# Fetching and weighing of the last tokens' gathered expert activations spread over the rounds of the V stage, with per-slot semaphores and a later start of the row additions

A Trainium2 kernel in raw Bass, reviewed for correctness before it was run.

## The reference

~~~python
import jax, jax.numpy as jnp
from jax import lax
import numpy as np
D_MODEL = 1024
BATCH = 1
SEQ = 512
DEPTH = 2
CHUNK = 64
D_MIX = D_MODEL
D_CONV = D_MIX // 2
D_POOL = D_MIX - D_CONV
CONV_HEADS = 8
CONV_WIDTH = 31
POOL_WINDOWS = (2, 4, 8, 16)
N_POOL_GROUPS = len(POOL_WINDOWS)
POOL_GROUP = D_POOL // N_POOL_GROUPS
D_IN = 2 * D_CONV + D_POOL
PEER_HEADS = 8
N_KEYS = 128
N_EXPERTS = N_KEYS * N_KEYS
D_KEY = 256
D_HALF = D_KEY // 2
PEER_TOPK = 16
PEER_BLOCK = 128
EPS = 1e-6
kernel_name = "hybrid_conv_pool_peer_encoder"
def rmsnorm(x, g):
    xf = x.astype(jnp.float32)
    y = xf * lax.rsqrt(jnp.mean(xf * xf, axis=-1, keepdims=True) + EPS)
    return (y * g.astype(jnp.float32)).astype(x.dtype)
def modulate(h, shift, scale):
    return h * (1 + scale[:, None, :]) + shift[:, None, :]
def conv_mixer(z_val, z_gate, w_dw, b_dw, ln_g, ln_b):
    u = z_val * jax.nn.sigmoid(z_gate)
    y = lax.conv_general_dilated(
        u, w_dw[:, None, :], window_strides=(1,),
        padding=[(CONV_WIDTH - 1, 0)],
        dimension_numbers=("NWC", "WIO", "NWC"),
        feature_group_count=D_CONV) + b_dw
    yf = y.astype(jnp.float32)
    mu = jnp.mean(yf, axis=-1, keepdims=True)
    var = jnp.mean(jnp.square(yf - mu), axis=-1, keepdims=True)
    yn = (yf - mu) * lax.rsqrt(var + EPS) * ln_g.astype(jnp.float32) + ln_b.astype(jnp.float32)
    return jax.nn.silu(yn).astype(z_val.dtype)
def pool_mixer(z, w_grp, b_grp, scale):
    B, S, _ = z.shape
    zf = z.astype(jnp.float32)
    cs = jnp.cumsum(zf, axis=1)
    t1 = jnp.arange(1, S + 1, dtype=jnp.float32)[None, :, None]
    outs = []
    for g, w in enumerate(POOL_WINDOWS):
        sl = slice(g * POOL_GROUP, (g + 1) * POOL_GROUP)
        csg = cs[:, :, sl]
        lagged = jnp.pad(csg, ((0, 0), (w, 0), (0, 0)))[:, :S]
        cnt = jnp.minimum(t1, float(w))
        outs.append((csg - lagged) / cnt - zf[:, :, sl])
    p = jnp.concatenate(outs, axis=-1).astype(z.dtype).reshape(B, S, N_POOL_GROUPS, POOL_GROUP)
    y = jnp.einsum("bsgc,gcd->bsgd", p, w_grp) + b_grp
    return y.reshape(B, S, D_POOL) * scale
def peer(h, w_q, sub_keys, u_tab, v_tab):
    B, S, D = h.shape
    T = B * S
    hf = h.reshape(T, D)
    q = (hf @ w_q).reshape(T, PEER_HEADS, 2, D_HALF)
    s = jnp.einsum("thpd,hpkd->thpk", q, sub_keys).astype(jnp.float32)
    top_v, top_i = lax.top_k(s, PEER_TOPK)
    comb = (top_v[:, :, 0, :, None] + top_v[:, :, 1, None, :]).reshape(
        T, PEER_HEADS, PEER_TOPK * PEER_TOPK)
    best_v, best_j = lax.top_k(comb, PEER_TOPK)
    i1 = jnp.take_along_axis(top_i[:, :, 0], best_j // PEER_TOPK, axis=-1)
    i2 = jnp.take_along_axis(top_i[:, :, 1], best_j % PEER_TOPK, axis=-1)
    idx = (i1 * N_KEYS + i2).astype(jnp.int32)
    gate = jax.nn.softmax(best_v, axis=-1).astype(h.dtype)
    M = PEER_HEADS * PEER_TOPK
    nb = T // PEER_BLOCK
    xs = hf.reshape(nb, PEER_BLOCK, D)
    ids = idx.reshape(nb, PEER_BLOCK, M)
    gs = gate.reshape(nb, PEER_BLOCK, M)
    def block(args):
        xb, ib, gb = args
        a = jnp.einsum("tmd,td->tm", u_tab[ib], xb)
        wgt = gb * jax.nn.gelu(a, approximate=False)
        return jnp.einsum("tm,tmd->td", wgt, v_tab[ib])
    y = lax.map(block, (xs, ids, gs))
    return y.reshape(B, S, D)
def setup_inputs(seed: int = 0) -> dict:
    key = jax.random.key(seed)
    ks = jax.random.split(key, 24)
    f32 = jnp.float32
    D = D_MODEL
    def nrm(k, shape, scale):
        return jax.random.normal(k, shape, f32) * scale
    return {
        "x": nrm(ks[0], (BATCH, SEQ, D), 1.0),
        "c": nrm(ks[1], (BATCH, D), 1.0),
        "w_ada": nrm(ks[2], (DEPTH, D, 6 * D), 0.5 * D ** -0.5),
        "b_ada": nrm(ks[3], (DEPTH, 6 * D), 0.02),
        "norm1_g": 1.0 + nrm(ks[4], (DEPTH, D), 0.05),
        "norm2_g": 1.0 + nrm(ks[5], (DEPTH, D), 0.05),
        "w_in": nrm(ks[6], (DEPTH, D, D_IN), D ** -0.5),
        "w_out": nrm(ks[7], (DEPTH, D_MIX, D), D_MIX ** -0.5),
        "conv_w": nrm(ks[8], (DEPTH, CONV_WIDTH, D_CONV), CONV_WIDTH ** -0.5),
        "conv_b": nrm(ks[9], (DEPTH, D_CONV), 0.02),
        "conv_ln_g": 1.0 + nrm(ks[10], (DEPTH, D_CONV), 0.05),
        "conv_ln_b": nrm(ks[11], (DEPTH, D_CONV), 0.02),
        "pool_w": nrm(ks[12], (DEPTH, N_POOL_GROUPS, POOL_GROUP, POOL_GROUP), POOL_GROUP ** -0.5),
        "pool_b": nrm(ks[13], (DEPTH, N_POOL_GROUPS, POOL_GROUP), 0.02),
        "pool_scale": 1.0 + nrm(ks[14], (DEPTH, D_POOL), 0.1),
        "peer_wq": nrm(ks[15], (DEPTH, D, PEER_HEADS * D_KEY), D ** -0.5),
        "peer_keys": nrm(ks[16], (DEPTH, PEER_HEADS, 2, N_KEYS, D_HALF), D_HALF ** -0.5),
        "peer_u": nrm(ks[17], (DEPTH, N_EXPERTS, D), D ** -0.5),
        "peer_v": nrm(ks[18], (DEPTH, N_EXPERTS, D), (PEER_HEADS * PEER_TOPK) ** -0.5),
        "final_g": 1.0 + nrm(ks[19], (D,), 0.05),
    }
def reference(x, c, w_ada, b_ada, norm1_g, norm2_g, w_in, w_out, conv_w, conv_b,
              conv_ln_g, conv_ln_b, pool_w, pool_b, pool_scale, peer_wq, peer_keys,
              peer_u, peer_v, final_g):
    cond = jax.nn.silu(c)
    for l in range(DEPTH):
        mod = cond @ w_ada[l] + b_ada[l]
        sh1, sc1, g1, sh2, sc2, g2 = jnp.split(mod, 6, axis=-1)
        h = modulate(rmsnorm(x, norm1_g[l]), sh1, sc1)
        z = h @ w_in[l]
        ya = conv_mixer(z[..., :D_CONV], z[..., D_CONV:2 * D_CONV],
                        conv_w[l], conv_b[l], conv_ln_g[l], conv_ln_b[l])
        yb = pool_mixer(z[..., 2 * D_CONV:], pool_w[l], pool_b[l], pool_scale[l])
        mix = jnp.concatenate([ya, yb], axis=-1) @ w_out[l]
        x = x + g1[:, None, :] * mix
        h = modulate(rmsnorm(x, norm2_g[l]), sh2, sc2)
        x = x + g2[:, None, :] * peer(h, peer_wq[l], peer_keys[l], peer_u[l], peer_v[l])
    return rmsnorm(x, final_g)
_drawn_inputs = setup_inputs
def setup_inputs(seed=0):
    import zlib
    import numpy as np
    out = dict(_drawn_inputs(seed))
    spreads = {}
    factors = {'norm1_g': 3.355,
     'norm2_g': 8.0,
     'conv_b': 8.0,
     'conv_ln_g': 5.498,
     'conv_ln_b': 8.0,
     'pool_b': 8.0,
     'peer_wq': 2.858,
     'peer_keys': 2.828,
     'peer_u': 3.158,
     'peer_v': 2.842}
    for name, (base, spread) in spreads.items():
        noise = np.random.default_rng([zlib.crc32(name.encode()), seed]).standard_normal(out[name].shape)
        drawn = base * np.exp(spread * noise) if base else spread * noise
        out[name] = __import__('jax').numpy.asarray(drawn.astype(out[name].dtype))
    for name, factor in factors.items():
        out[name] = (out[name] * factor).astype(out[name].dtype)
    return out
~~~

## The kernel before

This version passed the check below.

Parts that the change does not touch are left out, as marked.

~~~python
from contextlib import ExitStack
import concourse.bass as bass
from concourse import mybir
ALU = mybir.AluOpType
ACT = mybir.ActivationFunctionType
AX_X = mybir.AxisListType.X
F32 = mybir.dt.float32
F32R = mybir.dt.float32r
F16 = mybir.dt.float16
U32 = mybir.dt.uint32
I32 = mybir.dt.int32
P = 128
LOWEST = -3.4028234e38
GATE_UP = 16384.0
COL_NORM1, COL_NORM2, COL_BADA = 0, 8, 16
COL_CONVB, COL_LNG, COL_LNB, COL_POOLB, COL_POOLS, COL_CONVW = 64, 68, 72, 76, 80, 84
def hybrid_encoder(nc, x_in, c_in, ada_t, win_t, wout_t, wq_t, u_t, v_t, keys_in, poolw_in, small_in,
                   finalg_in, ident_in, out):
    DEPTH, N_ADA = ada_t.shape[0], ada_t.shape[1]
    D = ada_t.shape[3]
    KC = D // P
    LAST = DEPTH - 1
    T = x_in.shape[2]
    N_WIN, N_WOUT, N_WQ, N_U, N_V = (w.shape[1] for w in (win_t, wout_t, wq_t, u_t, v_t))
    CONV = N_WIN // 3
    TAPS = 31
    WINDOWS = (2, 4, 8, 16)
    HEADS, TOPK = N_WQ // 2, 16
    SEGS = 2 * HEADS
    TT = T // P
    EPS = 1e-6
    RING = 4
    SHARED = 4
    PE_TAPS = TAPS + SHARED
    OWN_LOW = N_WIN + 2
    TAPS_PER_LOW = 6
    GATED_AT = {18: 1, 32: 2, 48: 3}
    EARLY_LATER = 4
    LATER_SLOTS = 4
    UPAD, ZPAD = TAPS - 1, max(WINDOWS)
    stages, base = {}, 0
    for name, n in (("win", N_WIN), ("wout", N_WOUT), ("wq", N_WQ), ("u", N_U), ("v", N_V)):
        assert n % RING == 0
        stages[name] = base
        base += n
    CHUNKS = base
    ROUNDS = CHUNKS // RING
    ADA_STEP = 2
    ADA_ROUNDS = N_ADA // ADA_STEP
    ADA_FIRST = 2 * KC
    LATER = N_ADA - ADA_FIRST
    RETRIEVING = 10 * N_U // 32
    OWN = 64
    TD = T - OWN
    PICKS = HEADS * TOPK
    PER_ROW = P // OWN
    TURNS = PICKS // PER_ROW
    ROWS = 3
    TOK = 8
    EARLY, LATE = RETRIEVING + 2 * RING, TD // TOK
    GTOK = 64
    GBLOCKS = TD // GTOK
    G_OF = [(GBLOCKS + 1) // 2, GBLOCKS // 2]
    ADD_FIRST = 6
    ADD_LAST = ADD_FIRST + TURNS // ROWS
    assert TURNS % ROWS == 1
    ADA_AT = 1
    GCH = GTOK // TOK
    PER_BANK = 512 // P
    ga_dram = nc.dram_tensor("ga_scratch", [N_U, P, T], F32, kind="Internal").ap()
    g_dram = nc.dram_tensor("g_scratch", [GBLOCKS, P, N_U, GTOK], F32, kind="Internal").ap()
    ctx = ExitStack()
    with ctx:
        def sb(name, shape, dt=F32):
            return ctx.enter_context(nc.sbuf_tensor(name, shape, dt))
        def sem(name):
            return ctx.enter_context(nc.semaphore(name))
        x = sb("x", [P, KC, T])
        h = sb("h", [P, KC, T])
        h_hi = sb("h_hi", [P, KC, T], F32R)
        h_lo = sb("h_lo", [P, KC, T], F32R)
        ring = sb("ring", [P, RING, KC * P])
        w_hi = sb("w_hi", [P, 2, KC * P], F32R)
        w_lo = sb("w_lo", [P, 2, KC * P], F32R)
        v_hi = sb("v_hi", [P, 2, T], F32R)
        v_lo = sb("v_lo", [P, 2, T], F32R)
        norm_tmp = sb("norm_tmp", [P, 4, T])
        scratch = sb("scratch", [P, 32 * T])
        u_pad = sb("u_pad", [P, CONV, UPAD + T])
        z_pad = sb("z_pad", [P, CONV, ZPAD + T])
        keys = sb("keys", [P, SEGS * P])
        small = sb("small", [P, COL_CONVW + CONV * TAPS])
        ones = sb("ones", [P, P])
        ident = sb("ident", [P, P])
        iota_b = sb("iota_b", [P, P], F16)
        iota_f = sb("iota_f", [P, 16])
        inv_count = sb("inv_count", [P, 16])
        cond = sb("cond", [P, D])
        finalg = sb("finalg", [P, KC])
        mod_sum = sb("mod_sum", [P, N_ADA])
        mod = sb("mod", [P, N_ADA])
        coef = sb("coef", [P, 2, KC])
        fold = sb("fold", [P, OWN])
# ... lines 104 to 127 left out
        v_rows = v_t.rearrange("l e p d -> (l e p) d")
        ga_cells = ga_dram.rearrange("e p t -> (e p t)").unsqueeze(1)
        u_flat, z_flat = (t[:, :, :].rearrange("p c t -> p (c t)") for t in (u_pad, z_pad))
        own_rows = [u_flat[:, 0:D], u_flat[:, D:2 * D], z_flat[:, 0:D]]
        picked = [z_flat[:, D + n * PICKS:D + (n + 1) * PICKS] for n in range(3)]
        i1_t, i2_t, ghi_t, glo_t = (keys[:, n * T:n * T + TD] for n in range(4))
        own_i, own_e, own_g, own_w = (keys[:, n * T + TD:(n + 1) * T] for n in range(4))
        keys_v = keys[:, :].rearrange("p (s k) -> p s k", k=P)
        hf = h[:, :, :].rearrange("p c t -> p (c t)")
        i1_f, i2_f, gate = (hf[:, n * T:(n + 1) * T].rearrange("p (a m) -> p a m", a=TT) for n in range(3))
        rest = hf[:, 3 * T:8 * T]
        vals = rest[:, 0:256].rearrange("p (s k) -> p s k", k=TOPK)
        idx_u = rest[:, 256:512].bitcast(U32).rearrange("p (s k) -> p s k", k=TOPK)
        idx_f = rest[:, 512:768].rearrange("p (s k) -> p s k", k=TOPK)
        best = rest[:, 768:896].rearrange("p (s k) -> p s k", k=TOPK)
        bj = rest[:, 896:1024].bitcast(U32)
        ja_u = rest[:, 1024:1152].bitcast(U32)
        jb_u = rest[:, 1152:1280].bitcast(U32)
        ja_f = rest[:, 1280:1408].rearrange("p (s k) -> p s k", k=TOPK)
        jb_f = rest[:, 1408:1536].rearrange("p (s k) -> p s k", k=TOPK)
# ... lines 148 to 153 left out
            if EARLY_LATER <= n < 3 * KC:
                return hf[:, s * D:(s + 1) * D]
            return part((0 if n < EARLY_LATER else 16) + 2 * s, 2)
        hb = hf.bitcast(F16)
        hot2 = hb[:, 0:2 * TOK * P].rearrange("p (b j i) -> p b j i", b=2, j=TOK)
        hot1 = hb[:, 2 * TOK * P:6 * TOK * P].rearrange("p (b j q i) -> p b j q i", b=2, j=TOK, q=2)
        bank = ctx.enter_context(nc.psum_tensor("bank", [P, 8, 512], F32))
        tile_landed = [sem(f"tile_landed{s}") for s in range(RING)]
        tile_used = [sem(f"tile_used{s}") for s in range(RING)]
        x_landed, const_landed, cond_landed = sem("x_landed"), sem("const_landed"), sem("cond_landed")
        small_landed, poolw_landed, keys_landed = sem("small_landed"), sem("poolw_landed"), sem("keys_landed")
        consts_made, cond_ready = sem("consts_made"), sem("cond_ready")
        x_new = sem("x_new")
        squared, summed, var_ready, root_ready = sem("squared"), sem("summed"), sem("var_ready"), sem("root_ready")
        diag_ready, spread, down_done = sem("diag_ready"), sem("spread"), sem("down_done")
        scaled, h_ready = sem("scaled"), sem("h_ready")
        dve_step, act_step, pool_step = sem("dve_step"), sem("act_step"), sem("pool_step")
        coef_ready = sem("coef_ready")
        ada_landed = [sem(f"ada_landed{s}") for s in range(RING)]
        ada_used = [sem(f"ada_used{s}") for s in range(RING)]
        later_landed = [sem(f"later_landed{s}") for s in range(LATER_SLOTS)]
        later_used = [sem(f"later_used{s}") for s in range(LATER_SLOTS)]
        sig_ready, u_ready, z_ready = sem("sig_ready"), sem("u_ready"), sem("z_ready")
        pads_zeroed, pooled_ready, pool_product = sem("pads_zeroed"), sem("pooled_ready"), sem("pool_product")
        conv_ready, centered, ln_squared, normed = sem("conv_ready"), sem("centered"), sem("ln_squared"), sem("normed")
        ln_summed = sem("ln_summed")
        taps_made, conv_last, conv_part, last_ready = sem("taps_made"), sem("conv_last"), sem("conv_part"), sem("last_ready")
        mix_a_ready, mix_b_ready = sem("mix_a_ready"), sem("mix_b_ready")
        hi_ready_h, lo_ready_h = sem("hi_ready_h"), sem("lo_ready_h")
        q_ready, score_product, score_ready = sem("q_ready"), sem("score_product"), sem("score_ready")
        split_hi, chunk_done, gelu_done = sem("split_hi"), sem("chunk_done"), sem("gelu_done")
        ga_stored = [sem(f"ga_stored{s}") for s in range(RING)]
        retrieved, exp_done, gate_ready = sem("retrieved"), sem("exp_done"), sem("gate_ready")
        turned = sem("turned")
        hot_ready, gate_product, gate_copied = sem("hot_ready"), sem("gate_product"), sem("gate_copied")
        g_stored = [sem(f"g_stored{b}") for b in range(2)]
        ga_landed = [sem(f"ga_landed{s}") for s in range(RING)]
        g_landed = [sem(f"g_landed{s}") for s in range(2)]
        w_step, v_high, w_ready = sem("w_step"), sem("v_high"), sem("w_ready")
        own_ready, own_spread, cells_landed = sem("own_ready"), sem("own_spread"), sem("cells_landed")
        rows_landed = [sem(f"rows_landed{n}") for n in range(ROWS)]
        rows_used, own_done = sem("rows_used"), sem("own_done")
        own_weighed = sem("own_weighed")
        out_ready, out_stored = sem("out_ready"), sem("out_stored")
        ROOTS = 3
        def wait_landed(eng, l, first, n):
            eng.wait_ge(tile_landed[n % RING], 16 * ROUNDS * l + 16 * first + 16 * (n // RING) + 16)
        def wait_hi(eng, l, first, n):
            eng.wait_ge(split_hi, CHUNKS * l + RING * first + (n + 1))
        def wait_lo(eng, l, first, n):
            eng.wait_ge(tile_used[n % RING], ROUNDS * l + first + (n // RING) + 2)
        def wait_product(eng, l, first, n):
            eng.wait_ge(chunk_done, CHUNKS * l + RING * first + (n + 3))
        def wait_ada(eng, sems, base, l, s, r):
            eng.wait_ge(sems[s], base * (ADA_FIRST // RING) + base * ADA_ROUNDS * l + base * r + base)
        def settle(eng):
            eng.nop(nofuse=True)
        block = ctx.enter_context(nc.Block())
        @block.sync
        def _(sp):
            sp.dma_start(x[:, :, :], x_in).then_inc(x_landed, 16)
            sp.dma_start(cond[:, :], c_in.to_broadcast([P, D])).then_inc(cond_landed, 16)
            sp.dma_start(finalg[:, :], finalg_in).then_inc(const_landed, 16)
            sp.dma_start(ident[:, :], ident_in).then_inc(const_landed, 16)
            with sp.Fori(0, ADA_FIRST // RING) as r:
                for s in range(RING):
                    sp.wait_ge(ada_used[s], r + 1)
                    sp.dma_start(ada[:, s, :], ada_t[0, RING * r + s]).then_inc(ada_landed[s], 16)
            def load_tile(l, src, i, first, n):
                sp.wait_ge(tile_used[n % RING], ROUNDS * l + first + (n // RING + 1))
                sp.dma_start(ring[:, n % RING, :], src[l, i]).then_inc(tile_landed[n % RING], 16)
            def load_later(n):
                sp.wait_ge(later_used[n % LATER_SLOTS], n // LATER_SLOTS + 1)
                sp.dma_start(later(n), ada_t[0, ADA_FIRST + n]).then_inc(later_landed[n % LATER_SLOTS], 16)
            with sp.Fori(0, DEPTH) as l:
                for n in range(6):
                    load_tile(l, win_t, n, 0, stages["win"] + n)
                with sp.If(l < 1):
                    for n in range(EARLY_LATER):
# ... lines 233 to 262 left out
                def load_back(first, n):
                    c, slot = RING * first + n, n % RING
                    sp.wait_ge(w_ready, N_V * l + RING * first + (n + 1))
                    if n % 2:
                        pair = n // 2 % 2
                        sp.dma_start(g_in[:, pair, :, :], g_dram[:, :, bass.ds(RING * first + (n - 1), 2), :]
                                     .rearrange("b p c t -> p b (c t)")).then_inc(g_landed[pair], 16)
                    sp.dma_start(ga_in[:, slot, :], ga_dram[c][:, 0:TD]).then_inc(ga_landed[slot], 16)
# ... lines 271 to 279 left out
                for s in range(RING):
                    sp.wait_ge(ga_stored[s], 16 * (N_U // RING) * l + 16 * (N_U // RING) + 16)
                settle(sp)
                def rounds(start, end, with_ada):
                    with sp.Fori(start, end) as r:
# ... lines 285 to 294 left out
                with sp.Else():
                    rounds(ADA_AT, ADA_AT + ADA_ROUNDS, False)
                rounds(ADA_AT + ADA_ROUNDS, N_V // RING - 1, False)
            for k in range(KC):
                sp.wait_ge(out_ready, k + 1)
# ... lines 300 to 302 left out
        def _(pe):
# ... lines 304 to 339 left out
            IN_ORDER = list(range(KC))
# ... lines 341 to 379 left out
            with pe.Fori(0, DEPTH) as l:
# ... lines 381 to 446 left out
                pe.wait_ge(score_ready, 4 * TT * l + 4 * TT)
                settle(pe)
                with pe.Fori(0, RETRIEVING // RING + 1) as r:
                    for s in range(RING):
# ... lines 451 to 472 left out
                def down_chunk(r, s, first=False):
                    b = s % 2
                    wait_hi(pe, l, r, stages["v"] + s)
                    pe.wait_ge(w_ready, N_V * l + RING * r + (s + 1 + RING))
                    for k in list(range(2, KC)) + [0, 1]:
                        if first and k == 0:
# ... lines 479 to 488 left out
                for s in range(RING):
                    down_chunk(0, s, first=(s == 0))
                with pe.Fori(1, N_V // RING - 1) as r:
                    for s in range(RING):
                        down_chunk(r, s)
                for s in range(RING - 1):
                    down_chunk(N_V // RING - 1, s)
                r, s = N_V // RING - 1, RING - 1
                b = s % 2
                wait_hi(pe, l, r, stages["v"] + s)
                wait_lo(pe, l, r, stages["v"] + s)
                pe.wait_ge(w_ready, N_V * l + RING * r + (s + 1 + RING))
                pe.wait_ge(own_done, l + 1)
                for k in range(KC):
# ... lines 503 to 512 left out
        def _(act):
# ... lines 514 to 531 left out
            with act.Fori(0, DEPTH) as l:
# ... lines 533 to 618 left out
                for r in range(RETRIEVING // RING, EARLY // RING):
                    for s in range(RING):
                        hi(r, stages["u"] + s + 2)
                        gelu(r, s)
                act.wait_ge(own_ready, l + 1)
                for half in range(PER_ROW):
                    for own, of in zip((own_i, own_e, own_g), picked):
                        act.dma_start(own[half * OWN:(half + 1) * OWN, :], of[P - OWN:P, half * TURNS:(half + 1) * TURNS])\
                           .then_inc(own_spread, 16)
                def gate_block(pair, b):
                    for n in range(GCH):
# ... lines 630 to 652 left out
                def split_v(r, n):
                    b = n % 2
                    act.wait_ge(w_step, N_V * l + RING * r + (n + 1))
                    wait_product(act, l, r, stages["v"] + n - 2)
                    copy(v_hi[:, b, 0:TD], ga_in[:, n % RING, :]).then_inc(v_high, 1)
                split_v(0, 0)
                split_v(0, 1)
                def high_rounds(start, end):
                    with act.Fori(start, end) as r:
                        for s in range(RING):
                            split_v(r, s + 2)
                            hi(r, stages["v"] + s + 2)
                high_rounds(0, N_V // RING - 1)
                for s in range(RING - 2):
                    split_v(N_V // RING - 1, s + 2)
                    hi(N_V // RING - 1, stages["v"] + s + 2)
            for k in range(KC):
                square(2 * DEPTH, k)
            root(ROOTS * DEPTH)
        @block.gpsimd
        def _(pool):
            pool.memset(ones[:, :], 1.0).then_inc(consts_made, 1)
            pool.iota(iota_i, [[1, P]], base=0, channel_multiplier=0).then_inc(pool_step, 1)
            pool.wait_ge(pool_step, 1)
            pool.tensor_copy(iota_f[:, :], iota_i[:, 0:16]).then_inc(pool_step, 1)
            pool.tensor_copy(iota_b[:, :], iota_i).then_inc(consts_made, 1)
            pool.memset(row_base[:, :], 0.0).then_inc(consts_made, 1)
            pool.wait_ge(consts_made, 3)
            pool.iota(iota_i[:, 0:1], [[1, 1]], base=T - P, channel_multiplier=1).then_inc(pool_step, 1)
            pool.wait_ge(pool_step, 3)
            pool.tensor_copy(own_token[:, :], iota_i[:, 0:1]).then_inc(consts_made, 1)
            for l in range(DEPTH):
                pool.wait_ge(x_new, 2 * KC * l + KC)
                pool.memset(u_pad[:, :, 0:UPAD], 0.0)
                pool.memset(z_pad[:, :, 0:ZPAD], 0.0)
                pool.memset(psum_a[:, :, 0:ZPAD], 0.0).then_inc(pads_zeroed, 1)
                pool.wait_ge(pads_zeroed, l + 1)
                def lo(first, n):
                    wait_hi(pool, l, first, n)
                    pool.tensor_tensor(w_lo[:, n % 2, :], ring[:, n % RING, :], w_hi[:, n % 2, :].bitcast(F32),
                                       ALU.subtract).then_inc(tile_used[n % RING], 1)
                for n in range(OWN_LOW, N_WIN + RING):
                    lo(0, n)
                with pool.Fori(N_WIN // RING + 1, (stages["u"] + EARLY) // RING) as r:
                    for s in range(RING):
                        lo(r, s)
                pool.wait_ge(own_spread, 96 * l + 96)
                def fetch_rows(n):
                    pool.wait_ge(rows_used, TURNS * l + n + 1)
                    pool.indirect_dma_start(own_rows[n % ROWS], None, v_rows,
                                            bass.IndirectOffsetOnAxis(ap=own_i[:, n:n + 1].bitcast(U32), axis=0))\
                        .then_inc(rows_landed[n % ROWS], 16)
                for n in range(ROWS):
                    fetch_rows(n)
                for s in range(RING):
                    pool.wait_ge(ga_stored[s], 16 * (N_U // RING) * l + 16 * (N_U // RING) + 16)
                for n in range(TURNS):
                    pool.indirect_dma_start(own_w[:, n:n + 1], None, ga_cells,
                                            bass.IndirectOffsetOnAxis(ap=own_e[:, n:n + 1].bitcast(U32), axis=0))\
                        .then_inc(cells_landed, 16)
                for n in range(ROWS, TURNS):
                    fetch_rows(n)
        @block.vector
        def _(dve):
            steps = [0]
            POOL_STEPS = sum(w.bit_length() - 1 + 2 for w in WINDOWS)
            STEPS = 3 * 6 + 4 + (CONV - 1) * TAPS - SHARED + 1 + POOL_STEPS + TT * (5 * (SEGS + HEADS) + 12) + 14
            dve.nop().then_inc(w_ready, RING)
            dve.nop().then_inc(rows_used, ROWS)
            dve.wait_ge(consts_made, 4)
            dve.tensor_scalar(inv_count[:, :], iota_f[:, :], 1.0, None, ALU.add).then_inc(dve_step, 1)
            dve.wait_ge(dve_step, 1)
            dve.reciprocal(inv_count[:, :], inv_count[:, :]).then_inc(dve_step, 1)
            dve.wait_ge(dve_step, 2)
            dve.wait_ge(const_landed, 32)
            dve.tensor_tensor(fold[:, :], ident[:, 0:OWN], ident[:, OWN:P], ALU.add).then_inc(dve_step, 1)
            dve.wait_ge(dve_step, 3)
            dve.wait_ge(x_landed, 16)
            dve.nop().then_inc(x_new, KC)
            FIRST = 3
            for s in range(RING):
                dve.nop().then_inc(ada_used[s], 1)
            for s in range(LATER_SLOTS):
                dve.nop().then_inc(later_used[s], 1)
            def modulate_later(n):
                dve.wait_ge(later_landed[n % LATER_SLOTS], 16 * (n // LATER_SLOTS) + 16)
                dve.scalar_tensor_tensor(later(n), later(n), 1.0, cond[:, :], ALU.mult, ALU.mult,
                                         accum_out=mod_sum[:, ADA_FIRST + n:ADA_FIRST + n + 1])\
                   .then_inc(later_used[n % LATER_SLOTS], 1)
            def wait_later(n):
                for s in range(LATER_SLOTS):
                    dve.wait_ge(later_used[s], n // LATER_SLOTS + 1)
            def modulate(s, m):
                dve.scalar_tensor_tensor(ada[:, s, :], ada[:, s, :], 1.0, cond[:, :], ALU.mult, ALU.mult,
                                         accum_out=mod_sum[:, bass.ds(m, 1)]).then_inc(ada_used[s], 1)
            dve.wait_ge(cond_ready, 1)
            with dve.Fori(0, ADA_FIRST // RING) as r:
                for s in range(RING):
                    dve.wait_ge(ada_landed[s], 16 * r + 16)
                    modulate(s, RING * r + s)
# ... lines 753 to 755 left out
            def rstd(l, n_root, width):
# ... lines 757 to 760 left out
                for a in range(TT):
                    cols = slice(a * P, (a + 1) * P)
                    ins = dve.scalar_tensor_tensor(norm_tmp[:, 2, cols], bank[:, 0, cols], 1.0 / width, ident[:, :],
                                                   ALU.mult, ALU.mult, accum_out=t[:, a:a + 1])
                link(ins)
                dve.tensor_scalar(v, t, EPS, None, ALU.add).then_inc(var_ready, 1)
                dve.wait_ge(root_ready, n_root + 1)
                link(dve.reciprocal(r, r0))
# ... lines 769 to 772 left out
                for a in range(TT):
                    ins = dve.tensor_scalar(diag[:, a, :], ident[:, :], r[:, a:a + 1], None, ALU.mult)
                ins.then_inc(diag_ready, 1)
                dve.wait_ge(spread, n_root + 1)
# ... lines 777 to 783 left out
            with dve.Fori(0, DEPTH) as l:
# ... lines 785 to 838 left out
                def conv(j, n_taps):
                    dve.wait_ge(u_ready, CONV * l + (j + 1))
                    for k in range(n_taps):
# ... lines 842 to 848 left out
                        elif k == 1:
                            count(dve.tensor_scalar(acc, src, w, None, ALU.mult))
                        else:
                            count(dve.scalar_tensor_tensor(acc, src, w, acc, ALU.mult, ALU.add))
# ... lines 853 to 921 left out
                def every(n, make):
                    for s in range(n):
                        count(make(s))
                    dve.wait_ge(dve_step, STEPS * l + (FIRST + steps[0]))
                    settle(dve)
                def top16(n, values, spare, v_of, i_of):
                    every(n, lambda s: dve.max(v_of(s)[:, 0:8], values(s)))
# ... lines 929 to 940 left out
                for a in range(TT):
                    dve.wait_ge(score_ready, 4 * TT * l + 4 * (a + 1))
                    settle(dve)
                    sc_a = scores[:, a, :, :]
                    sc_c = sc_a.rearrange("p s k -> p (s k)").rearrange("p (s k) -> p s k", k=TOPK * TOPK)
                    top16(SEGS, lambda s: sc_a[:, s, :], lambda s: big_s[:, s, :], lambda s: vals[:, s, :],
                          lambda s: idx_u[:, s, :])
                    link(dve.tensor_tensor(big_4, v2[:, :, 0, :].unsqueeze(3).to_broadcast(shape4),
                                           v2[:, :, 1, :].unsqueeze(2).to_broadcast(shape4), ALU.add))
                    settle(dve)
                    top16(HEADS, lambda s: big_c[:, s, :], lambda s: sc_c[:, s, :], lambda s: best[:, s, :],
                          lambda s: bj_v[:, s, :])
                    count(dve.tensor_scalar(ja_u, bj, 4, None, ALU.logical_shift_right))
                    link(dve.tensor_scalar(jb_u, bj, TOPK - 1, None, ALU.bitwise_and))
                    count(dve.tensor_copy(idx_f[:, :, :], idx_u[:, :, :]))
                    count(dve.tensor_copy(ja_f.rearrange("p s k -> p (s k)"), ja_u))
# ... lines 957 to 965 left out
                dve.wait_ge(exp_done, l + 1)
                gate_v = gate.rearrange("p a (h k) -> p (a h) k", k=TOPK)
                link(dve.tensor_reduce(gsum, gate_v, AX_X, ALU.add))
                link(dve.reciprocal(ginv, gsum))
                dve.tensor_tensor(gate_v, gate_v, ginv.unsqueeze(2).to_broadcast([P, TT * HEADS, TOPK]), ALU.mult)\
                   .then_inc(gate_ready, 1)
                row_f, cell_f = rest[:, 512:512 + PICKS], rest[:, 768:768 + PICKS]
                link(dve.scalar_tensor_tensor(row_f, i1_f[:, TT - 1, :], float(P), i2_f[:, TT - 1, :], ALU.mult, ALU.add))
                count(dve.tensor_scalar(cell_f, row_f, float(T), own_token[:, 0:1], ALU.mult, ALU.add))
                link(dve.tensor_scalar(row_f, row_f, row_base[:, 0:1], None, ALU.add))
                count(dve.tensor_copy(picked[0].bitcast(U32), row_f))
                count(dve.tensor_copy(picked[1].bitcast(U32), cell_f))
                count(dve.tensor_scalar(row_base[:, :], row_base[:, :], float(N_U * P), None, ALU.add))
                dve.wait_ge(gate_ready, l + 1)
                link(dve.tensor_copy(picked[2], gate[:, TT - 1, :]))
                dve.nop().then_inc(own_ready, 1)
                dve.wait_ge(turned, l + 1)
                count(dve.tensor_copy(i1_t, bank[:, 2, 0:TD]))
                count(dve.tensor_copy(i2_t, bank[:, 3, 0:TD]))
                gb = hf[:, 3 * T:4 * T].bitcast(F16)[:, 0:TD]
                link(dve.tensor_scalar(gb, bank[:, 4, 0:TD], GATE_UP, None, ALU.mult))
                link(dve.tensor_copy(ghi_t, gb))
                link(dve.scalar_tensor_tensor(glo_t, bank[:, 4, 0:TD], GATE_UP, ghi_t, ALU.mult, ALU.subtract))
                settle(dve)
                with dve.Fori(0, LATE // RING) as r:
                    for s in range(RING):
                        b = s % 2
                        wait_hi(dve, l, r + (stages["u"] + EARLY) // RING, s)
                        dve.tensor_tensor(w_lo[:, b, :], ring[:, s, :], w_hi[:, b, :].bitcast(F32), ALU.subtract)\
                           .then_inc(tile_used[s], 1)
                        dve.wait_ge(gate_product, LATE * l + RING * r + (s + 1))
                        for j in range(TOK):
                            t = RING * TOK * r + (s * TOK + j)
                            col = bass.ds(t, 1)
                            dve.tensor_scalar(hot2[:, b, j, :], iota_b[:, :], i2_t[:, col], None, ALU.is_equal)
                            for q, g_part in enumerate((ghi_t, glo_t)):
                                ins = dve.tensor_scalar(hot1[:, b, j, q, :], iota_b[:, :], i1_t[:, col], g_part[:, col],
                                                        ALU.is_equal, ALU.mult)
                        ins.then_inc(hot_ready, 1)
                def add(n, s):
                    dve.wait_ge(rows_landed[s], 16 * (TURNS // ROWS + (s < TURNS % ROWS)) * l + 16 * n + 16)
                    dve.wait_ge(rows_used, TURNS * l + ROWS * n + (ROWS + s))
                    dve.scalar_tensor_tensor(own_y, own_rows[s], own_w[:, bass.ds(ROWS * n + s, 1)], own_y,
                                             ALU.mult, ALU.add).then_inc(rows_used, 1)
                with dve.Fori((EARLY + LATE) // RING, N_U // RING) as r:
                    for s in range(RING):
                        wait_hi(dve, l, r + stages["u"] // RING, s)
                        dve.tensor_tensor(w_lo[:, s % 2, :], ring[:, s, :], w_hi[:, s % 2, :].bitcast(F32), ALU.subtract)\
                           .then_inc(tile_used[s], 1)
                for b in range(2):
                    dve.wait_ge(g_stored[b], 16 * G_OF[b] * l + 16 * G_OF[b] + 16)
                dve.memset(own_y, 0.0).then_inc(own_weighed, 1)
                def weights(r, s):
                    dve.wait_ge(ga_landed[s % RING], 16 * (N_V // RING) * l + 16 * r + (16 * (s // RING) + 16))
                    dve.wait_ge(g_landed[s // 2 % 2], 16 * (N_V // RING) * l + 16 * r + (16 * (s // RING) + 16))
                    ga = ga_in[:, s % RING, :].rearrange("p (b t) -> p b t", t=GTOK)
                    dve.tensor_tensor(ga, ga, g_in[:, s // 2 % 2, :, s % 2 * GTOK:(s % 2 + 1) * GTOK], ALU.mult)\
                       .then_inc(w_step, 1)
                def low_halves(r, s):
                    b = s % 2
                    dve.wait_ge(v_high, N_V * l + RING * r + (s + 1))
                    dve.tensor_tensor(v_lo[:, b, 0:TD], ga_in[:, s, :], v_hi[:, b, 0:TD].bitcast(F32), ALU.subtract)\
                       .then_inc(w_ready, 1)
                    wait_hi(dve, l, r + stages["v"] // RING, s)
                    dve.tensor_tensor(w_lo[:, b, :], ring[:, s, :], w_hi[:, b, :].bitcast(F32), ALU.subtract)\
                       .then_inc(tile_used[s], 1)
                def step(r, s, with_ada, own, last=False):
                    low_halves(r, s)
                    if not last:
                        weights(r, s + 1)
                    if own:
                        own(r, s)
                    if with_ada and s < ADA_STEP:
                        wait_ada(dve, ada_landed, 16, l, s, r - ADA_AT)
                        modulate(s, ADA_STEP * (r - ADA_AT) + s)
                def rounds(start, end, with_ada, own):
                    with dve.Fori(start, end) as r:
                        for s in range(RING):
                            step(r, s, with_ada, own)
                def late_add(r, s):
                    if s < ROWS:
                        add(r - ADD_FIRST, s)
                def some_rounds(with_ada):
                    rounds(ADA_AT, ADD_FIRST, with_ada, None)
                    dve.wait_ge(cells_landed, 16 * TURNS * l + 16 * TURNS)
                    dve.tensor_tensor(own_w, own_w, own_g, ALU.mult).then_inc(own_weighed, 1)
                    dve.wait_ge(own_weighed, 2 * l + 2)
                    settle(dve)
                    rounds(ADD_FIRST, ADA_AT + ADA_ROUNDS, with_ada, late_add)
                weights(0, 0)
                rounds(0, ADA_AT, False, None)
                with dve.If(l < LAST):
                    some_rounds(True)
                with dve.Else():
                    some_rounds(False)
                rounds(ADA_AT + ADA_ROUNDS, ADD_LAST, False, late_add)
                add(TURNS // ROWS + 0 * l, 0)
                dve.wait_ge(rows_used, TURNS * l + TURNS + ROWS)
                dve.nop().then_inc(own_done, 1)
                rounds(ADD_LAST, N_V // RING - 1, False, None)
                for s in range(RING):
                    step(N_V // RING - 1, s, False, None, s == RING - 1)
                for k in range(KC):
                    dve.wait_ge(down_done, KC * l + (k + 1))
                    dve.scalar_tensor_tensor(x[:, k, :], bank[:, k, :], mod[:, 5 * KC + k:5 * KC + k + 1],
                                             x[:, k, :], ALU.mult, ALU.add).then_inc(x_new, 1)
                assert steps[0] == STEPS, steps
            steps[0] = 0
            norm(DEPTH, 2 * DEPTH, ROOTS * DEPTH, finalg, out_ready)
def kernel(**inputs):
    import numpy as np
    import concourse.bacc as bacc
    from concourse.bass_utils import run_bass_kernel_spmd
    L = inputs["w_ada"].shape[0]
    D = inputs["w_ada"].shape[1]
    KC = D // P
    def tiles(w):
        n = w.shape[2] // P
        return np.ascontiguousarray(w.reshape(L, KC, P, n, P).transpose(0, 3, 2, 1, 4).reshape(L, n, P, KC * P))
    def columns(v):
        return v.reshape(L, -1, P).transpose(0, 2, 1)
    a = {k: np.asarray(v) for k, v in inputs.items()}
    conv = a["conv_w"].shape[2] // P
    order = [b for j in range(conv) for b in (conv + j, j)] + list(range(2 * conv, 3 * conv))
    experts = a["peer_u"].shape[1] // P
    taps = a["conv_w"].transpose(0, 2, 1).reshape(L, conv, P, -1).transpose(0, 2, 1, 3).reshape(L, P, -1)
    arrays = {
        "x_in": a["x"][0].T.reshape(KC, P, -1).transpose(1, 0, 2),
        "c_in": a["c"],
        "ada_t": a["w_ada"].transpose(0, 2, 1).reshape(L, -1, P, D),
        "win_t": tiles(a["w_in"])[:, order],
        "wout_t": tiles(a["w_out"]),
        "wq_t": tiles(a["peer_wq"]),
        "u_t": a["peer_u"].reshape(L, experts, P, KC, P).transpose(0, 1, 4, 3, 2).reshape(L, experts, P, D),
        "v_t": a["peer_v"].reshape(L, experts, P, D),
        "keys_in": a["peer_keys"].transpose(0, 4, 1, 2, 3).reshape(L, P, -1, P),
        "poolw_in": a["pool_w"].transpose(0, 2, 1, 3),
        "small_in": np.concatenate([
            columns(a["norm1_g"]), columns(a["norm2_g"]), columns(a["b_ada"]), columns(a["conv_b"]),
            columns(a["conv_ln_g"]), columns(a["conv_ln_b"]), columns(a["pool_b"].reshape(L, -1)),
            columns(a["pool_scale"]), taps], axis=2),
        "finalg_in": a["final_g"].reshape(KC, P).T,
        "ident_in": np.eye(P, dtype=np.float32),
# ... lines 1109 to 1111 left out
    for name, v in arrays.items():
        arrays[name] = v = np.ascontiguousarray(v)
        args[name] = nc.dram_tensor(name, v.shape, mybir.dt.from_np(v.dtype), kind="ExternalInput").ap()
    seq = a["x"].shape[1]
    out = nc.dram_tensor("out", [P, KC, seq], F32, kind="ExternalOutput").ap()
# ... lines 1117 to 1120 left out
~~~

## The change

The last 64 tokens gather their expert rows and their GELU cells by indirect DMA. Previously all 64 cell gathers were issued in one burst, and one multiply by the gates weighed them before the additions began. Now Pool issues each cell gather together with its row gather, paced by `w_ready` one round ahead of use, and VectorE weighs three columns at the start of each adding round. `cells_landed` becomes one semaphore per slot, and the additions start at round 9 so that the gathers do not crowd the start of the V stage.

~~~diff
--- before.py
+++ after.py
@@ -60,9 +60,9 @@
     EARLY, LATE = RETRIEVING + 2 * RING, TD // TOK
     GTOK = 64
     GBLOCKS = TD // GTOK
     G_OF = [(GBLOCKS + 1) // 2, GBLOCKS // 2]
-    ADD_FIRST = 6
+    ADD_FIRST = 9
     ADD_LAST = ADD_FIRST + TURNS // ROWS
     assert TURNS % ROWS == 1
     ADA_AT = 1
     GCH = GTOK // TOK
@@ -189,9 +189,10 @@
         g_stored = [sem(f"g_stored{b}") for b in range(2)]
         ga_landed = [sem(f"ga_landed{s}") for s in range(RING)]
         g_landed = [sem(f"g_landed{s}") for s in range(2)]
         w_step, v_high, w_ready = sem("w_step"), sem("v_high"), sem("w_ready")
-        own_ready, own_spread, cells_landed = sem("own_ready"), sem("own_spread"), sem("cells_landed")
+        own_ready, own_spread = sem("own_ready"), sem("own_spread")
+        cells_landed = [sem(f"cells_landed{n}") for n in range(ROWS)]
         rows_landed = [sem(f"rows_landed{n}") for n in range(ROWS)]
         rows_used, own_done = sem("rows_used"), sem("own_done")
         own_weighed = sem("own_weighed")
         out_ready, out_stored = sem("out_ready"), sem("out_stored")
@@ -701,17 +702,17 @@
                     pool.wait_ge(rows_used, TURNS * l + n + 1)
                     pool.indirect_dma_start(own_rows[n % ROWS], None, v_rows,
                                             bass.IndirectOffsetOnAxis(ap=own_i[:, n:n + 1].bitcast(U32), axis=0))\
                         .then_inc(rows_landed[n % ROWS], 16)
-                for n in range(ROWS):
-                    fetch_rows(n)
+                def fetch_cells(n):
+                    pool.wait_ge(w_ready, N_V * l + RING * (ADD_FIRST - 1 + n // ROWS) + (n % ROWS + 1 + RING))
+                    pool.indirect_dma_start(own_w[:, n:n + 1], None, ga_cells,
+                                            bass.IndirectOffsetOnAxis(ap=own_e[:, n:n + 1].bitcast(U32), axis=0))\
+                        .then_inc(cells_landed[n % ROWS], 16)
                 for s in range(RING):
                     pool.wait_ge(ga_stored[s], 16 * (N_U // RING) * l + 16 * (N_U // RING) + 16)
                 for n in range(TURNS):
-                    pool.indirect_dma_start(own_w[:, n:n + 1], None, ga_cells,
-                                            bass.IndirectOffsetOnAxis(ap=own_e[:, n:n + 1].bitcast(U32), axis=0))\
-                        .then_inc(cells_landed, 16)
-                for n in range(ROWS, TURNS):
+                    fetch_cells(n)
                     fetch_rows(n)
         @block.vector
         def _(dve):
             steps = [0]
@@ -1001,10 +1002,18 @@
                             for q, g_part in enumerate((ghi_t, glo_t)):
                                 ins = dve.tensor_scalar(hot1[:, b, j, q, :], iota_b[:, :], i1_t[:, col], g_part[:, col],
                                                         ALU.is_equal, ALU.mult)
                         ins.then_inc(hot_ready, 1)
+                WEIGHED = 1 + (TURNS + ROWS - 1) // ROWS
+                OF_SLOT = [TURNS // ROWS + (s < TURNS % ROWS) for s in range(ROWS)]
+                def weigh(n, slots):
+                    for s in range(slots):
+                        dve.wait_ge(cells_landed[s], 16 * OF_SLOT[s] * l + 16 * n + 16)
+                    cols = bass.ds(ROWS * n, slots)
+                    dve.tensor_tensor(own_w[:, cols], own_w[:, cols], own_g[:, cols], ALU.mult).then_inc(own_weighed, 1)
                 def add(n, s):
-                    dve.wait_ge(rows_landed[s], 16 * (TURNS // ROWS + (s < TURNS % ROWS)) * l + 16 * n + 16)
+                    dve.wait_ge(rows_landed[s], 16 * OF_SLOT[s] * l + 16 * n + 16)
+                    dve.wait_ge(own_weighed, WEIGHED * l + n + 2)
                     dve.wait_ge(rows_used, TURNS * l + ROWS * n + (ROWS + s))
                     dve.scalar_tensor_tensor(own_y, own_rows[s], own_w[:, bass.ds(ROWS * n + s, 1)], own_y,
                                              ALU.mult, ALU.add).then_inc(rows_used, 1)
                 with dve.Fori((EARLY + LATE) // RING, N_U // RING) as r:
@@ -1043,23 +1052,22 @@
                         for s in range(RING):
                             step(r, s, with_ada, own)
                 def late_add(r, s):
                     if s < ROWS:
+                        if s == 0:
+                            weigh(r - ADD_FIRST, ROWS)
                         add(r - ADD_FIRST, s)
                 def some_rounds(with_ada):
                     rounds(ADA_AT, ADD_FIRST, with_ada, None)
-                    dve.wait_ge(cells_landed, 16 * TURNS * l + 16 * TURNS)
-                    dve.tensor_tensor(own_w, own_w, own_g, ALU.mult).then_inc(own_weighed, 1)
-                    dve.wait_ge(own_weighed, 2 * l + 2)
-                    settle(dve)
                     rounds(ADD_FIRST, ADA_AT + ADA_ROUNDS, with_ada, late_add)
                 weights(0, 0)
                 rounds(0, ADA_AT, False, None)
                 with dve.If(l < LAST):
                     some_rounds(True)
                 with dve.Else():
                     some_rounds(False)
                 rounds(ADA_AT + ADA_ROUNDS, ADD_LAST, False, late_add)
+                weigh(TURNS // ROWS + 0 * l, TURNS % ROWS)
                 add(TURNS // ROWS + 0 * l, 0)
                 dve.wait_ge(rows_used, TURNS * l + TURNS + ROWS)
                 dve.nop().then_inc(own_done, 1)
                 rounds(ADD_LAST, N_V // RING - 1, False, None)
~~~

## The check

The check is the build for the chip, then a run in the instruction-level simulator with its race detector on. The run must end, and the outputs must be finite and agree with the reference within bounds. The ways it can end:

A. it passes
B. a data race: two accesses to the same memory (SBUF, PSUM or DRAM) that nothing orders, a PSUM bank conflict among them
C. a semaphore race: a wait that different increments can meet, or an increment or clear that is not ordered with a wait and can change what the wait sees
D. deadlock or hang: instructions wait on each other for ever, whether the build finds the cycle, the simulator stops, or the run times out
E. NaN or inf turns up in an output or on the way
F. wrong values: finite, but they differ from the reference by more than the check allows
G. a read of memory that was never written or still holds another tile's data, or an access out of bounds
H. the build refuses the kernel: no space, an operand or instruction that the hardware rules do not allow, or a check of the builder such as low-precision accumulation
I. the chip stops the program with an error

## The review, before the run

Constants: TURNS = 64, ROWS = 3, RING = 4, N_V = 128. ADD_FIRST = 9, so ADD_LAST = 9 + 21 = 30. ADA ends at round 25, and `N_V // RING - 1` = 31.

**Loop ranges.** The round ranges are 0..1, 1..9, 9..25, 25..30 and 30..31, then the unrolled last round. None is empty. `late_add` covers groups m = 0..20 and the tail does group 21 with one slot. Columns run from 0 to 63, inside `own_w`. Safe.

**`own_weighed`.** Each layer has one memset and 22 `weigh` calls, and WEIGHED = 1 + 22 = 23. `add(n)` waits for `WEIGHED * l + n + 2`, which is the memset plus groups 0..n. Safe.

**`rows_landed` and `rows_used`.** `fetch_rows(n)` waits for n + 1, which with the initial 3 means that add n-3 is done. That add waited for the slot's previous landing, so each row semaphore has one DMA in flight. Safe.

**Deadlock.** Cells of group m need `low_halves` of round 8 + m. Rows of group m need adds of group m-1, in the same round. `weigh(m)` comes in round 9 + m. The last cell, n = 63, needs round 29, slot 0, which precedes the tail. `own_done` is needed only by PE's last chunk. No cycle.

**Data lifetime.** `own_e` and `own_g` now live until the tail, but `own_w` and the row fetches already lived that long in the same `keys` region. `ga_cells` reads finish before `own_done`, hence before the next layer. Column writes by DMA are byte-disjoint from the three columns VectorE is weighing. Dropping `settle(dve)` loses no ordering, because `add` has its own `own_weighed` wait.

**`cells_landed[s]`: the least trustworthy place.** A DMA semaphore should have one DMA in flight when a wait asks for a partial count. The Trainium skill's page "DMA: Bandwidth & Descriptors" says that two DMAs in flight on one semaphore can let a wait pass before the first has landed, and that one queue does not order completions.

`fetch_cells(n)` waits only for `RING * (ADD_FIRST - 1 + n // ROWS) + (n % ROWS + 1 + RING)`. Take n = 3 in layer 0: 4 × 9 + 5 = 41. That value is reached when `low_halves(9, 0)` finishes. In `step`, the order is `low_halves(r, s)`, `weights(r, s + 1)`, then `own(r, s)`. So `weigh(0, 3)`, which waits for `cells_landed[0] >= 16`, comes after the increment that releases cell 3.

Nothing else holds Pool back. Before cell 3 it runs `fetch_rows(2)`, which needs `rows_used >= 3`, true from the start. Cell 0 was issued a round earlier, but no engine has waited for its landing when cell 3 is issued. Both add 16 to `cells_landed[0]`, and the wait for 16 can be met by a mix of the two. The same holds for every group m with n = 3m and 3m + 3.

Slots 1 and 2 are safe through Pool's program order. Cell 3m + 4 comes after `fetch_rows(3m + 3)`, which waits for `add(m, 0)`, and that follows `weigh(m)`. Slot 0 lacks this because `fetch_cells(n)` stands before `fetch_rows(n)`.

In time, the first gather was issued a whole round earlier and will normally have landed, so values would probably be right and finite. The order exists only in timing, which a race detector does not accept. Issuing the rows first, or waiting for one step more of `w_ready`, would close it. The other per-slot DMA semaphores visible here release a load only after the previous landing was consumed.

**Build and numerics.** Two more semaphores, dynamic slices of the same kind as before, and the same product in float32. No concern.

Chances: A 20%, B 6%, C 67%, D 3%, E 0.5%, F 1%, G 0.5%, H 1.5%, I 0.5%.

Forecast: C

## The result

The version failed with a semaphore race.

~~~text
SemaphoreRace: DVE (I-10348) waits for semaphore $195 cells_landed0 >= 16, which can be met by Pool (I-5208) (incremented it to 16) and also by Pool (I-5232) (incremented it to 32): on hardware the wait may pass after either.
~~~

## The repair

A later version passed the same check. Against the failing version:

~~~diff
--- before.py
+++ after.py
@@ -698,19 +698,19 @@
                     for s in range(RING):
                         lo(r, s)
                 pool.wait_ge(own_spread, 96 * l + 96)
                 def fetch_rows(n):
                     pool.wait_ge(rows_used, TURNS * l + n + 1)
                     pool.indirect_dma_start(own_rows[n % ROWS], None, v_rows,
                                             bass.IndirectOffsetOnAxis(ap=own_i[:, n:n + 1].bitcast(U32), axis=0))\
                         .then_inc(rows_landed[n % ROWS], 16)
                 def fetch_cells(n):
-                    pool.wait_ge(w_ready, N_V * l + RING * (ADD_FIRST - 1 + n // ROWS) + (n % ROWS + 1 + RING))
+                    pool.wait_ge(w_ready, N_V * l + RING * (ADD_FIRST - 1 + n // ROWS) + (n % ROWS + 2 + RING))
                     pool.indirect_dma_start(own_w[:, n:n + 1], None, ga_cells,
                                             bass.IndirectOffsetOnAxis(ap=own_e[:, n:n + 1].bitcast(U32), axis=0))\
                         .then_inc(cells_landed[n % ROWS], 16)
                 for s in range(RING):
                     pool.wait_ge(ga_stored[s], 16 * (N_U // RING) * l + 16 * (N_U // RING) + 16)
                 for n in range(TURNS):
                     fetch_cells(n)
                     fetch_rows(n)
         @block.vector
~~~

## Why

**The fault.** `cells_landed[s]` counts every third cell gather, and `weigh` asks for a partial count with `dve.wait_ge(cells_landed[s], 16 * OF_SLOT[s] * l + 16 * n + 16)`. That is sound only if the gather it asks for is known to have landed before the slot's next gather is issued. Issuing the next one after this wait has passed would give that, and for slot 0 nothing does.

The release is `pool.wait_ge(w_ready, N_V * l + RING * (ADD_FIRST - 1 + n // ROWS) + (n % ROWS + 1 + RING))`. For n = 3 and l = 0 it asks for 4 × (8 + 1) + (0 + 1 + 4) = 41. `w_ready` starts at 4 and gains one per `low_halves`, so it reaches 41 when `low_halves(9, 0)` writes `v_lo`.

VectorE's order within that step is:

1. `low_halves(9, 0)`, whose increment makes 41 and frees Pool.
2. `weights(9, 1)`.
3. `own(9, 0)`, whose `weigh(0, 3)` waits for `cells_landed[0]` >= 16.

The increment stands before the wait. None of Pool's other waits before cell 3 depends on `weigh`; the last of them is in `fetch_rows(2)`, which needs `rows_used` >= 3. `dve.nop().then_inc(rows_used, ROWS)` meets that at the start.

**The message.** Only gathers with n % 3 = 0 add to `cells_landed[0]`. The increment to 16 is therefore cell 0 of layer 0, and the increment to 32 is cell 3. The wait for 16 is the one with l = 0 and n = 0, in round 9. Nothing orders it before cell 3's increment, so either one can satisfy it, as the message says. By the same arithmetic every later pair of cells 3m and 3m + 3 within a layer is exposed. The message shows only the first.

**Slots 1 and 2.** Cell 3m + 4 follows `fetch_rows(3m + 3)` in Pool's order. That fetch waits for `rows_used` >= 3m + 4 in layer 0, which means `add(m, 0)` is done, and so `weigh(m)` too. Cell 3m + 5 comes later still. Slot 0 lacks this because `fetch_cells(n)` stands before `fetch_rows(n)`.

**The repair.** One constant changes: `n % ROWS + 1 + RING` becomes `n % ROWS + 2 + RING`. Cell 3 now needs 42, which only `low_halves(9, 1)` gives. On VectorE that increment comes after `weigh(0, 3)` and its waits. The wait for 16 has therefore passed, with cell 0 landed, before Pool may issue cell 3.

This is a cure, because it adds the missing order and leaves one gather in flight per slot. It does not make the loop wait on itself. The third cell of group m is released by `low_halves(8 + m, 3)`, still before `weigh(m)` in round 9 + m. The last cell, n = 63, needs `low_halves(29, 1)`, before the tail `weigh`. For slots 1 and 2 the new constant moves the release by `w_ready` one step later.

**Lines without a part in it.** `ADD_FIRST = 9` moves both sides together. The `own_weighed` counts (1 + 22 per layer), the `rows_landed` waits and the removed `settle(dve)` are unchanged by the repair, which passed.

**Not settled.** The failing run gives no output values. Whether the two gathers ever overlapped in simulated time is not shown.

## On a chip

It could do harm: the Trainium skill's page "DMA: Bandwidth & Descriptors" says that two DMAs in flight on one semaphore can let a wait pass early, since each engine's completion adds its own share. `weigh` could then multiply part of a column before its cell lands, and the sum for the last 64 tokens could take a stale or unweighed value. Cell 0 is released a full round before cell 3, so by the code this should be rare; no chip run is shown.

## The review in hindsight

The review forecast C and named the semaphore, the two gathers and the wait that the tool reported.

The deciding step was to turn the release into a number and place it inside `step`: "That value is reached when `low_halves(9, 0)` finishes", set against `own(r, s)`, which runs `weigh` later in the same step. It then checked the other possible source of order, `fetch_rows(2)`, and found it met from the start.

Separating slot 0 from slots 1 and 2 by Pool's program order explains why the message concerns `cells_landed0`. Of the two cures it offered, waiting for one step more of `w_ready` is exactly the repair that passed. Issuing the rows first also follows from the code, but it was not run.

## What to carry to other kernels

When one total wait on a DMA semaphore is split into partial counts, check for each slot that the next DMA on that semaphore is issued only after the previous one is known to have landed. If a progress counter releases the DMA and no other wait of its issuer gives the order, put numbers in and find which instruction makes the increment: it must stand after the wait in the consumer's order, not merely in the same step. Check every slot separately, because program order on the issuing engine may protect some of them and not the first.
